# A change to a kernel

A Trainium2 kernel in raw Bass. Each change is traced through the code before it is run; then its result is given, and at the end why.

## The inputs

From the reference program:

~~~python
D_MODEL = 1024
BATCH = 1
SEQ = 512
DEPTH = 4
N_MIXERS = 3
N_A_LAYERS = (DEPTH + 2) // 3
N_B_LAYERS = (DEPTH + 1) // 3
N_C_LAYERS = DEPTH // 3
NORM_EPS = 1e-6
NEG_BIG = -1e30
LB_FLOOR = 1e-30
A_WIDTH = D_MODEL
A_HEAD_DIM = 128
A_HEADS = A_WIDTH // A_HEAD_DIM
A_CHUNK = 64
B_HEAD_DIM = 64
B_HEADS = D_MODEL // B_HEAD_DIM
B_WIDTH = B_HEADS * B_HEAD_DIM
DILATED_GROUPS = ((128, 1), (512, 4), (2048, 16))
B_N_GROUPS = len(DILATED_GROUPS)
ALIBI_MAX_EXP = 8.0
C_WIDTH = D_MODEL
C_CHUNK = 128
C_GROUPS = 8
C_GROUP_DIM = C_WIDTH // C_GROUPS
kernel_name = 'hybrid_hgrn2_dilated_gmlp'
_drawn_inputs = setup_inputs
def setup_inputs(seed: int = 0) -> dict:
    key = jax.random.key(seed)
    ks = jax.random.split(key, 16)
    nrm = jax.random.normal
    f32 = jnp.float32
    return {
        'x': nrm(ks[0], (BATCH, SEQ, D_MODEL), f32),
        'norm_w': 1.0 + 0.02 * nrm(ks[1], (DEPTH, D_MODEL), f32),
        'a_w_in': nrm(ks[2], (N_A_LAYERS, D_MODEL, 4 * A_WIDTH), f32) * D_MODEL ** -0.5,
        'a_lower_bounds': 0.1 * nrm(ks[3], (N_A_LAYERS, A_WIDTH), f32),
        'a_o_norm_w': 1.0 + 0.02 * nrm(ks[4], (N_A_LAYERS, A_HEAD_DIM), f32),
        'a_w_out': nrm(ks[5], (N_A_LAYERS, A_WIDTH, D_MODEL), f32) * A_WIDTH ** -0.5,
        'b_w_in': nrm(ks[6], (N_B_LAYERS, D_MODEL, (3 * B_N_GROUPS + 1) * B_WIDTH), f32) * D_MODEL ** -0.5,
        'b_q_norm_w': 1.0 + 0.02 * nrm(ks[7], (N_B_LAYERS, B_N_GROUPS, B_HEAD_DIM), f32),
        'b_k_norm_w': 1.0 + 0.02 * nrm(ks[8], (N_B_LAYERS, B_N_GROUPS, B_HEAD_DIM), f32),
        'b_w_out': nrm(ks[9], (N_B_LAYERS, B_WIDTH, D_MODEL), f32) * B_WIDTH ** -0.5,
        'c_w_in': nrm(ks[10], (N_C_LAYERS, D_MODEL, 3 * C_WIDTH), f32) * D_MODEL ** -0.5,
        'c_v_norm_w': 1.0 + 0.02 * nrm(ks[11], (N_C_LAYERS, C_WIDTH), f32),
        'c_v_norm_b': 0.02 * nrm(ks[12], (N_C_LAYERS, C_WIDTH), f32),
        'c_w_s': nrm(ks[13], (N_C_LAYERS, C_GROUPS, C_CHUNK, C_CHUNK), f32) * C_CHUNK ** -0.5,
        'c_b_s': 1.0 + 0.1 * nrm(ks[14], (N_C_LAYERS, C_GROUPS, C_CHUNK), f32),
        'c_w_out': nrm(ks[15], (N_C_LAYERS, C_WIDTH, D_MODEL), f32) * C_WIDTH ** -0.5,
    }
def setup_inputs(seed=0):
    import zlib
    import numpy as np
    out = dict(_drawn_inputs(seed))
    spreads = {}
    factors = {'a_lower_bounds': 8.0,
     'a_o_norm_w': 3.845,
     'b_q_norm_w': 8.0,
     'b_k_norm_w': 8.0,
     'c_v_norm_w': 8.0,
     'c_v_norm_b': 8.0}
    for name, (base, spread) in spreads.items():
        noise = np.random.default_rng([zlib.crc32(name.encode()), seed]).standard_normal(out[name].shape)
        drawn = base * np.exp(spread * noise) if base else spread * noise
        out[name] = __import__('jax').numpy.asarray(drawn.astype(out[name].dtype))
    for name, factor in factors.items():
        out[name] = (out[name] * factor).astype(out[name].dtype)
    return out
~~~

## The kernel

This version passes the check below. Parts that the changes do not touch are left out, as marked.

~~~python
from contextlib import ExitStack
import numpy as np
import concourse.bass as bass
from concourse import mybir
F32 = mybir.dt.float32
F32R = mybir.dt.float32r
U8 = mybir.dt.uint8
ALU = mybir.AluOpType
ACT = mybir.ActivationFunctionType
AX = mybir.AxisListType.X
P = 128
D = 1024
S = 512
KT = D // P
TT = S // P
HEADS = D // P
# ... lines 17 to 21 left out
A_PARTS = (1, 0, 2, 3)
B_PARTS = (0, 1, 3, 4, 2, 5, 8, 6, 7, 9)
B_RING = (0, 1, 4, 5, 2, 6, 7, 4, 5, 3)
A_CHUNKS, B_CHUNKS, OUT_CHUNKS = len(A_PARTS), len(B_PARTS), 8
# ... lines 26 to 31 left out
LEVELS = 7
QUADS = (2, 8, 32)
WINDOW = 32
WINDOWS = P // WINDOW
VISIT_ENDS = (WINDOWS, 2 * WINDOWS, 3 * WINDOWS, 4 * WINDOWS)
BLOCKS_OF = (((0, 0), (1, 0)), ((2, 0), (3, 0)), ((0, 1), (1, 1), (2, 1)), ((3, 1), (0, 2), (1, 2), (2, 2), (3, 2)))
# ... lines 38 to 47 stand in the diff
DIL = (1, 4, 16)
B_UNITS = 8
B_BANKS = B_UNITS + 2
V0_BANK, GATE_BANK = 4, 9
UNIT_BANK = (0, 1, 2, 3, 5, 6, 7, 8)
# ... lines 53 to 61 left out
LAYER_IN = (HEADS * A_CHUNKS, HEADS * B_CHUNKS, C_V_CHUNKS + C_UG_CHUNKS, HEADS * A_CHUNKS)
IN0 = [sum(LAYER_IN[:n]) + OUT_CHUNKS * n for n in range(4)]
# ... lines 64 to 77 left out
    last = C_V_CHUNKS + C_UG_CHUNKS - 2
# ... lines 79 to 82 left out
    ident = np.eye(P, dtype=np.float32)
# ... lines 84 to 89 left out
    at = 3 * WINDOW // 2
    for m in QUADS[:-1]:
        for blocks, back in (((1, 2, 3), 1), ((2, 3), 2), ((3,), 3)):
# ... lines 93 to 96 left out
    before = np.where(j >= i, j - i - P, MASKED)
# ... lines 98 to 106 left out
def build(nc, x, norm_w, a_w_in, a_lower_bounds, a_o_norm_w, a_w_out, b_w_in, b_q_norm_w, b_k_norm_w,
# ... lines 108 to 114 left out
    with ctx:
# ... lines 116 to 125 left out
        ident = sb("ident", [P, P])
# ... lines 127 to 135 left out
        def carve(start, *shape):
            n = int(np.prod(shape))
            assert start + n <= SCRATCH
            v = scratch[:, start:start + n]
            if len(shape) == 2:
                v = v.rearrange("p (a b) -> p a b", a=shape[0])
            if len(shape) == 3:
                v = v.rearrange("p (a b c) -> p a b c", a=shape[0], b=shape[1])
            return v, start + n
        zeros, ones_row = scratch[:, 0:P], scratch[0:1, P:2 * P]
# ... lines 146 to 152 stand in the diff
        a_gate, at = carve(at, 2, S)
# ... lines 154 to 160 stand in the diff
        a_ss, at = carve(at, 3, TT)
# ... lines 162 to 167 stand in the diff
        b_v0, at = carve(at, TT, P)
        b_sg, at = carve(at, S)
        b_g, at = carve(at, 2, S)
        b_lse, _ = carve(at, 2, S)
        b_s0, at = carve(at, 2, 2, 256)
        b_wt, _ = carve(at, 2, S)
        b_s1, at = carve(at, 2, 2, 256)
        b_s = (b_s0, b_s1)
        b_w, b_t = b_wt[:, 0], b_wt[:, 1]
        b_pt, at = carve(at, 2, S)
        b_p = (b_pt, b_qk[:, 0:2], b_pt, b_qk[:, 0:2])
        b_raw, at = carve(at, 3 * TT, 256)
        b_v, at = carve(at, 2, 2 * TT, P)
        b_vf, at = carve(at, S)
        b_sq, at = carve(at, S)
        b_dist, at = carve(at, 4 * P)
        b_d = b_lse[:, 0]
        b_ss, at = carve(at, 3 * TT * 4)
        b_rs, at = carve(at, 3 * TT * 4)
        b_m, at = carve(at, 4 * B_SLOTS)
        b_l, at = carve(at, 4 * B_SLOTS)
        b_rl, at = carve(at, 4 * B_SLOTS)
        b_lnl, at = carve(at, 4 * B_SLOTS)
        slope = sb("slope", [P, 48])
        at = 0
        c_v, at = carve(at, TT, D)
        c_base, at = carve(at, HEADS, P)
        c_ones, at = carve(at, P)
        c_ws, at = carve(at, HEADS, P)
        c_wt, at = carve(at, HEADS, P)
        c_bs, at = carve(at, HEADS, P)
        c_sp, at = carve(at, S)
        c_x2, at = carve(at, 2, S)
        c_z, at = carve(at, 2, S)
        c_u, at = carve(at, 2, S)
        c_g, at = carve(at, 2, S)
        c_st, at = carve(at, TT, 12)
        c_mv, at = carve(at, TT, 4)
        causal, at = carve(at, P)
        ps = [ctx.enter_context(nc.psum_tensor(f"ps{n}", [P, S], F32)) for n in (0, 1)]
        scores2 = ctx.enter_context(nc.psum_tensor("scores2", [P, 2 * S], F32))
        ps += [scores2[:, 0:S], scores2[:, S:2 * S]]
        ps += [ctx.enter_context(nc.psum_tensor(f"ps{n}", [P, S], F32)) for n in range(4, 8)]
        acc = ps[0:2]
        score = ps[2:4]
# ... lines 213 to 218 left out
        s_mask = sem("s_mask")
# ... lines 220 to 259 left out
        qk_done = sem("qk_done")
# ... lines 261 to 264 left out
        g_ready = sem("g_ready")
        sd_done = sem("sd_done")
        sd_spread = sem("sd_spread")
        kT_ready = sem("kT_ready")
# ... lines 269 to 271 left out
        keys_moved = sem("keys_moved")
        queries_moved = sem("queries_moved")
        far_done = sem("far_done")
        t_step = sem("t_step")
        rs_done = sem("rs_done")
        o_ready = sem("o_ready")
# ... lines 278 to 344 left out
        def static(v):
            return isinstance(v, int)
# ... lines 347 to 361 left out
        def h_banks(n, t):
            if t == 1:
                return score
# ... lines 365 to 370 stand in the diff
            return bank[:, k * 2 * P:(k + 1) * 2 * P]
        def by_token(tokens):
            return tokens.rearrange("p (a r) -> p r a", r=DIL[1])
        def by_residue(bank):
            return bank[:].rearrange("p (r a) -> p r a", r=DIL[1])
# ... lines 376 to 449 left out
        def _(pool):
            pool.dma_start(ident[:], c_ident).then_inc(s_ident, 16)
# ... lines 452 to 460 left out
            pool.dma_start(a_mask[:], c_masks).then_inc(s_mask, 16)
# ... lines 462 to 486 stand in the diff
                    layer_a(n // 3)
        @block.tensor
        def _(pe):
            def feature_step(bank, ring, k, tokens=slice(0, S)):
# ... lines 491 to 615 left out
            def layer_a(n, idx):
                H0 = HEADS * idx
                def body(j, par, proj, mix, end):
# ... lines 619 to 621 left out
                    later = not static(h) or h > H0
# ... lines 623 to 630 left out
                    def own_and_pairs():
                        pe.wait_ge(qk_done, h + 1)
                        if later:
                            pe.wait_ge(st_step, h * 3)
                        for at, wide in ((0, S), (S, S // 2)):
                            products = a_qk[:, at:at + wide].rearrange("p (t w c) -> p w t c", t=TT, w=WINDOWS)
                            for w in range(WINDOWS):
                                to = score[0][w * WINDOW:(w + 1) * WINDOW, at // 4:(at + wide) // 4]
                                last = nc.tensor.matmul(to, a_ones, products[:, w], start=True, stop=True)
                                if at:
# ... lines 641 to 674 stand in the diff
                        pe.wait_ge(keys_moved, h * LEVELS + LEVELS)
                        if later:
# ... lines 677 to 683 stand in the diff
                        pe.wait_ge(vT_done, h + 1)
                        pe.wait_ge(sd_done, h * KEPT + KEPT)
                        for t in range(TT - 1):
                            last = nc.tensor.matmul(score[0][:, t * P:(t + 1) * P], a_kt[:, t], a_vt[:, t],
                                                    start=True, stop=True)
                        last.then_inc(kv_ready, 1)
                    def values():
                        pe.wait_ge(sd_spread, h * SPREAD + SPREAD)
                        pe.wait_ge(st_step, h * 3 + 3)
                        if later:
                            pe.wait_ge(on_done, h)
                        for t in range(TT):
# ... lines 696 to 702 stand in the diff
                        pe.wait_ge(on_done, h)
# ... lines 704 to 708 left out
                    def bank_free(c):
                        first = static(i) and i == 0
                        if c == 0 and not first:
                            pe.wait_ge(v_act, i + H0)
# ... lines 713 to 718 left out
                    last_proj = static(i) and i == HEADS - 1
# ... lines 720 to 737 left out
                    def last_tile(*ks):
                        for k in ks:
                            if k == 0:
                                pe.wait_ge(sd_spread, h * SPREAD + SPREAD)
                            wide(n, k, (3,))
                    def second_tile(*ks):
                        for k in ks:
                            if k == 0:
                                pe.wait_ge(gate_done, h + 1)
                            wide(n, k, (1,))
# ... lines 748 to 766 stand in the diff
                        turn_k()
# ... lines 768 to 776 left out
                        return
# ... lines 778 to 786 stand in the diff
                    if last_proj:
                        for k in range(3):
                            steps[24 + k] = [lambda k=k: gate_bank(k)]
                    if end:
# ... lines 791 to 1053 left out
        def _(act):
# ... lines 1055 to 1130 left out
            def split_y(n, k):
                act.wait_ge(y_done, KT * n + k + 1)
                nc.scalar.activation(op_hi[:, k], y[:, k], ACT.Copy).then_inc(y_hi, 1)
# ... lines 1134 to 1138 left out
            def layer_a(n, idx):
                H0, A0, per = HEADS * idx, ACC0[n], len(A_PARTS)
                def body(j, par, proj, mix, end):
# ... lines 1142 to 1155 left out
                    if mix:
                        act.wait_ge(vT_ready, h + 1)
                        if later:
                            act.wait_ge(o_ready, h)
                        nc.scalar.activation(a_vt, turn[0][:].rearrange("p (t c) -> p t c", t=TT),
                                             ACT.Copy).then_inc(vT_done, 1)
                    def root(of):
                        act.wait_ge(oms_done, of + 1)
                        if not static(of) or of > 0:
                            act.wait_ge(rs_done, of)
                        nc.scalar.activation(a_ss[:, 1], a_ss[:, 0], ACT.Sqrt, scale=1.0 / P,
# ... lines 1167 to 1183 stand in the diff
                        last.then_inc(sd_spread, 1)
                    last_proj = static(i) and i == HEADS - 1
                    if mix and not proj:
# ... lines 1187 to 1196 stand in the diff
                                act.wait_ge(out_ready, OUT_UNITS * n)
                        else:
                            act.wait_ge(acc_ready, i * 4 + A0)
                        ring = a_last_ring if static(i) and i == HEADS - 1 else a_ring
                        split_chunks(IN0[n], per, j, par, (2, 3), ring)
                        act.wait_ge(acc_ready, i * 4 + (A0 + 1))
                        if not (static(i) and i < 2):
                            act.wait_ge(g_ready, i * G_STEPS + G_STEPS * (H0 - 1))
                        if not (static(i) and i + H0 == 0):
                            act.wait_ge(kf_done, i + H0)
                        nc.scalar.activation(a_t[:, par, 0:S], acc[0][:], ACT.Sigmoid)
                        nc.scalar.activation(a_sig[:, 2], acc[0][:], ACT.Sigmoid, scale=-1.0).then_inc(f_act, 1)
# ... lines 1209 to 1221 stand in the diff
                            split_chunks(IN0[n], per, j if par == 0 else j + 1, 1 - par, (0, 1), a_ring)
                    if mix:
                        act.wait_ge(kT_ready, h + 1)
                        if later:
# ... lines 1226 to 1335 left out
                    def gate():
                        act.wait_ge(acc_ready, i * B_BANKS + (B0 + B_BANKS))
                        if not (static(i) and i < 2):
                            act.wait_ge(bg_done, i - 1)
                        nc.scalar.activation(by_token(b_g[:, par]), by_residue(acc[1]), ACT.Copy).then_inc(bgate_done, 1)
# ... lines 1341 to 1497 left out
        def _(dve):
# ... lines 1499 to 1502 left out
            def split_lo_chunk(n0, per, j, par, c, rings):
                split_lo(landed(n0, per, j, par, c)[0], rings(par, c), chunk(n0, per, j, par, c))
            def split_lo_out(n, c):
                split_lo((OUT0[n] + c) % RAW, OUT_RING[c], OUT0[n] + c)
# ... lines 1507 to 1545 left out
            def split_y(n, k):
                dve.wait_ge(y_hi, KT * n + k + 1)
                nc.vector.tensor_tensor(op_lo[:, k], y[:, k], op_hi[:, k].bitcast(F32),
                                        ALU.subtract).then_inc(y_lo, 1)
# ... lines 1550 to 1607 left out
            def layer_a(n, idx):
                H0 = HEADS * idx
# ... lines 1610 to 1613 left out
                def body(j, par, proj, mix, end):
                    i = j * 2 + par
# ... lines 1616 to 1621 stand in the diff
                    def forget():
                        dve.wait_ge(f_act, i + (H0 + 1))
                        one_minus, floor = bound[:, 1, idx, bass.ds(i, 1)], bound[:, 0, idx, bass.ds(i, 1)]
                        nc.vector.tensor_scalar(a_t[:, par, 0:S], a_t[:, par, 0:S], one_minus, floor, ALU.mult, ALU.add)
                        nc.vector.tensor_scalar(a_k[:, par], a_sig[:, 2], one_minus, None, ALU.mult).then_inc(kf_done, 1)
                        dve.wait_ge(kf_done, i + (H0 + 1))
                    def decays(which):
                        for s in which:
                            size = S >> s
                            at = 2 * S - 2 * size
                            pairs = a_t[:, par, at:at + size].rearrange("p (b u) -> p b u", u=2)
                            nc.vector.tensor_tensor(a_t[:, par, at + size:at + size + size // 2],
                                                    pairs[:, :, 0], pairs[:, :, 1], ALU.mult).then_inc(t_step, 1)
                            dve.wait_ge(t_step, i * LEVELS + (LEVELS * H0 + s + 1))
                    def query():
                        dve.wait_ge(q_act, i + (H0 + 1))
                        nc.vector.tensor_tensor(a_q[:, par], acc[1][:], a_sig[:, 0], ALU.mult).then_inc(q_done, 1)
                    def products():
                        q, k = a_q[:, par], a_k[:, par]
                        dve.wait_ge(q_done, i + (H0 + 1))
                        nc.vector.tensor_tensor(a_qk[:, 0:S], q, k, ALU.mult)
                        nc.vector.tensor_tensor(q, q, a_t[:, par, 0:S], ALU.mult).then_inc(qf_done, 1)
                    def pair_products():
                        q, k = a_q[:, par], a_k[:, par]
                        dve.wait_ge(qf_done, i + (H0 + 1))
                        nc.vector.tensor_tensor(a_qk[:, S:], q.rearrange("p (b u) -> p b u", u=2)[:, :, 1],
                                                k.rearrange("p (b u) -> p b u", u=2)[:, :, 0],
# ... lines 1649 to 1694 stand in the diff
                        nc.vector.copy_predicated(a_sw, mask, of).then_inc(sd_done, 1)
                    def keep_pairs():
                        to = a_sw.rearrange("p t (b u) -> p t b u", u=2)[:, :, :, 1]
                        mask = a_mask[:, WINDOW:3 * WINDOW // 2].unsqueeze(1).to_broadcast([P, TT, WINDOW // 2])
                        of = score[0][:, P:3 * P // 2].rearrange("p (t b) -> p t b", t=TT)
                        nc.vector.copy_predicated(to, mask, of).then_inc(sd_done, 1)
                    def keep_quad(r, back):
# ... lines 1702 to 1709 stand in the diff
                        nc.vector.copy_predicated(to, mask.unsqueeze(1).to_broadcast([P, TT, nb, wide]),
                                                  of).then_inc(sd_done, 1)
                    def carry():
                        dve.wait_ge(kv_ready, h + 1)
                        if later:
                            dve.wait_ge(o_ready, h)
                        nc.vector.tensor_copy(a_st[:, 0], score[0][:, 0:P]).then_inc(st_step, 1)
                        for t in (1, 2):
                            dve.wait_ge(st_step, h * 3 + t)
                            decay = a_t[:, prev, 2 * S - 8 + t:2 * S - 7 + t]
# ... lines 1720 to 1722 left out
                    def o_squares(of):
                        dve.wait_ge(sq_done, of + 1)
                        nc.vector.tensor_reduce(a_ss[:, 0], a_sq, AX, ALU.add).then_inc(oms_done, 1)
                    def o_norm(of):
                        dve.wait_ge(oroot_done, of + 1)
                        nc.vector.reciprocal(a_ss[:, 2], a_ss[:, 1]).then_inc(rs_done, 1)
                        dve.wait_ge(rs_done, of + 1)
                        if not static(of) or of > H0:
                            dve.wait_ge(oT_ready, of)
                        nc.vector.tensor_tensor(a_on, obank[:].rearrange("p (t c) -> p t c", t=TT),
                                                a_ss[:, 2].unsqueeze(2).to_broadcast([P, TT, P]),
                                                ALU.mult).then_inc(on_done, 1)
                    def into_y():
                        dve.wait_ge(oT_ready, h)
                        nc.vector.scalar_tensor_tensor(y[:, i - 2], turn[1][:], vec[:, 16 + idx:17 + idx],
# ... lines 1738 to 1848 stand in the diff
                dve.wait_ge(s_dist, 16)
                def body(j, par, proj, mix, end):
                    i = j * 2 + par
                    h = i - 1
                    prev = 1 - par
                    later = not static(h) or h > 0
                    def unit(u):
                        bank = acc[UNIT_BANK[u] % 2]
# ... lines 1857 to 1956 left out
                    def gate():
                        dve.wait_ge(sg_done, h + 1)
                        nc.vector.tensor_tensor(b_sg, b_sg, b_g[:, prev], ALU.mult).then_inc(bg_done, 1)
                    def into_y():
                        dve.wait_ge(mg_sub, h + 1)
                        dve.wait_ge(w_sig, h + 1)
                        nc.vector.tensor_tensor(b_d, b_d, b_w, ALU.mult).then_inc(mg_mul, 1)
                        dve.wait_ge(mg_mul, h + 1)
                        nc.vector.tensor_tensor(b_d, b_d, b_t, ALU.add).then_inc(mg_add, 1)
                        dve.wait_ge(mg_add, h + 1)
                        dve.wait_ge(bg_done, h + 1)
                        nc.vector.tensor_tensor(y[:, h], b_d, b_sg, ALU.mult).then_inc(y_done, 1)
# ... lines 1969 to 2168 left out
~~~

## The check

Each version is built for the chip and then run in the instruction-level simulator with its race detector on. The run must end, and the outputs must be finite and agree with the reference within bounds. A version can fail by a data race, a semaphore race, a deadlock, NaN or inf, wrong values, a read of memory that it has not written, or a refusal by the build. The simulator fills memory that was never written with NaN and refuses most reads of bytes that still belong to an earlier tile.

## Change 1, to the kernel above

~~~diff
--- before.py
+++ after.py
@@ -38,10 +38,12 @@
 BLOCK_ORDER = ((0, 0), (1, 0), (2, 0), (3, 0), (2, 1), (3, 1), (3, 2), (0, 1), (1, 1), (2, 2), (3, 3), (3, 4))
 G_STEPS = VISIT_ENDS[-1]
 KEPT = 2 + 3 * (len(QUADS) - 1)
+MOVES = 5
 SPREAD = 2
 QUAD_MASK = 3 * WINDOW // 2
+QUAD_AT = ((1, 0), (0, 192), (1, 192))
 MASKS = WINDOW + WINDOW // 2 + QUAD_MASK * (len(QUADS) - 1)
-SCRATCH = 15024
+SCRATCH = 15664
 SMALL_CONSTANTS = 10
 GELU_SCALE = 2 * (2 / np.pi) ** 0.5
 MASKED = -3e38
@@ -146,7 +148,7 @@
         at = 0
         a_qq, at = carve(at, 6, S)
         a_qq = a_qq.rearrange("p (h x) s -> p h x s", h=2)
-        a_q, a_far, a_farthest = a_qq[:, :, 0], a_qq[:, :, 1], a_qq[:, :, 2]
+        a_q, a_k12 = a_qq[:, :, 0], a_qq[:, :, 2]
         a_k, at = carve(at, 2, S)
         a_t, at = carve(at, 2, 2 * S)
         a_v, at = carve(at, 2, S)
@@ -154,7 +156,6 @@
         a_sig, at = carve(at, 3, S)
         a_vt, at = carve(at, TT, P)
         a_sd, at = carve(at, TT, P)
-        a_kt, at = carve(at, 3, P)
         a_st, at = carve(at, 3, P)
         a_sq, at = carve(at, TT, P)
         a_on, at = carve(at, TT, P)
@@ -162,6 +163,9 @@
         a_qk, at = carve(at, S + S // 2)
         a_sw, at = carve(at, TT, WINDOW)
         a_ones, at = carve(at, WINDOW)
+        a_q1, at = carve(at, 2, S)
+        a_q2, at = carve(at, 3, S)
+        a_kt = a_q2[:, 1, 0:3 * P].rearrange("p (t c) -> p t c", t=3)
         a_mask = sb("a_mask", [P, MASKS], U8)
         at = 0
         b_qk, at = carve(at, 6, S)
@@ -365,6 +369,13 @@
             if t == 2:
                 return (obank, spare)
             return turn
+        def q_level(r, side):
+            return (a_qq[:, side], a_q1, a_q2)[r]
+        def k_level(r, side):
+            return (a_k[:, side], a_k12[:, 0], a_k12[:, 1])[r]
+        def totals(side, m, u):
+            start = 2 * S - 2 * S // m
+            return a_t[:, side, start:start + S // m].rearrange("p (b u) -> p b u", u=u)
         def keys_from(u):
             return P if u == 0 else 0
         def slot_half(bank, k):
@@ -462,25 +473,41 @@
             def layer_a(idx):
                 H0 = HEADS * idx
                 def body(j, par, proj, mix, end):
-                    h = j * 2 + par + (H0 - 1)
-                    prev = 1 - par
-                    def move_keys(n):
+                    head = j * 2 + par + H0
+                    def move_keys(n, k):
                         m = 1 << n
                         nb = S // (2 * m)
-                        start = 2 * S - 2 * S // m
-                        decay = a_t[:, prev, start:start + 2 * nb].rearrange("p (b u) -> p b u", u=2)[:, :, 1]
-                        k = a_k[:, prev].rearrange("p (b u m) -> p b u m", u=2, m=m)[:, :, 0, :]
-                        if n:
-                            pool.wait_ge(keys_moved, h * LEVELS + n)
-                        nc.gpsimd.tensor_tensor(k, k, decay.unsqueeze(2).to_broadcast([P, nb, m]),
+                        k = k.rearrange("p (b u m) -> p b u m", u=2, m=m)[:, :, 0, :]
+                        nc.gpsimd.tensor_tensor(k, k, totals(par, m, 2)[:, :, 1].unsqueeze(2).to_broadcast([P, nb, m]),
                                                 ALU.mult).then_inc(keys_moved, 1)
-                    if mix:
-                        pool.wait_ge(qk_done, h + 1)
-                        move_keys(0)
-                        for r in range(len(QUADS)):
-                            pool.wait_ge(g_ready, h * G_STEPS + VISIT_ENDS[1 + r])
-                            move_keys(2 * r + 1)
-                            move_keys(2 * r + 2)
+                    def next_keys(r):
+                        m = QUADS[r]
+                        nb = S // (4 * m)
+                        pool.wait_ge(keys_moved, head * LEVELS + 2 * r + 1)
+                        k, to = (k_level(x, par).rearrange("p (b u m) -> p b u m", u=4, m=m) for x in (r, r + 1))
+                        near = totals(par, m, 4).rearrange("p b (v u) -> p b v u", u=2)[:, :, :, 1]
+                        far = totals(par, 2 * m, 2)[:, :, 1].unsqueeze(2).to_broadcast([P, nb, m])
+                        nc.gpsimd.tensor_tensor(to[:, :, 3], k[:, :, 3],
+                                                a_ones[:, 0:m].unsqueeze(1).to_broadcast([P, nb, m]), ALU.mult)
+                        nc.gpsimd.tensor_tensor(to[:, :, 1], k[:, :, 1], far, ALU.mult)
+                        nc.gpsimd.tensor_tensor(to[:, :, 2], k[:, :, 2],
+                                                near[:, :, 1].unsqueeze(2).to_broadcast([P, nb, m]), ALU.mult)
+                        nc.gpsimd.tensor_tensor(to[:, :, 0], k[:, :, 0],
+                                                near[:, :, 0].unsqueeze(2).to_broadcast([P, nb, m]),
+                                                ALU.mult).then_inc(keys_moved, 1)
+                        pool.wait_ge(keys_moved, head * LEVELS + 2 * r + 2)
+                        nc.gpsimd.tensor_tensor(to[:, :, 0], to[:, :, 0], far, ALU.mult).then_inc(keys_moved, 1)
+                    if proj:
+                        pool.wait_ge(qk_done, head + 1)
+                        move_keys(0, a_k[:, par])
+                        next_keys(0)
+                        if head:
+                            pool.wait_ge(kT_ready, head)
+                        next_keys(1)
+                        pool.wait_ge(g_ready, head * G_STEPS + VISIT_ENDS[3])
+                        for n in (5, 6):
+                            pool.wait_ge(keys_moved, head * LEVELS + n)
+                            move_keys(n, k_level(2, par))
                 iterations(body)
             for n in range(layers):
                 if n % 3 == 0:
@@ -641,34 +668,33 @@
                                     last.then_inc(g_ready, 1)
                     def quad_scores(r):
                         m = QUADS[r]
-                        bank = score[(r + 1) % 2]
                         pe.wait_ge(far_done, h * 6 + 2 * r + 2)
                         pe.wait_ge(keys_moved, h * LEVELS + 2 * r + 1)
                         if r == 0 and later:
                             pe.wait_ge(sd_spread, h * SPREAD)
-                        if r:
-                            pe.wait_ge(sd_done, h * KEPT + (2, 5)[r - 1])
+                        queries, of_keys = q_level(r, prev), k_level(r, prev)
                         if m == WINDOW:
-                            ends = [0] * WINDOWS
+                            ends = [QUAD_AT[r][1]] * WINDOWS
                             for group, n in BLOCK_ORDER:
                                 t, w = BLOCKS_OF[group][n]
                                 keys = slice(t * P + w * m, t * P + (w + 1) * m)
                                 start, wide = ends[group], (3 - w) * m
                                 ends[group] += wide
-                                last = nc.tensor.matmul(bank[group * m:(group + 1) * m, start:start + wide],
-                                                        a_k[:, prev, keys],
-                                                        a_qq[:, prev, 0:3 - w, keys.start + m:keys.stop + m],
+                                last = nc.tensor.matmul(score[1][group * m:(group + 1) * m, start:start + wide],
+                                                        of_keys[:, keys],
+                                                        queries[:, 0:3 - w, keys.start + m:keys.stop + m],
                                                         start=True, stop=True)
                                 if n + 1 == len(BLOCKS_OF[group]):
                                     last.then_inc(g_ready, 1)
                             return
+                        bank, at = score[QUAD_AT[r][0]], QUAD_AT[r][1]
                         for t in range(TT):
                             for w in range(WINDOWS):
                                 rows = slice(w * WINDOW, (w + 1) * WINDOW)
                                 keys = slice(t * P + w * WINDOW, t * P + (w + 1) * WINDOW)
-                                of = a_qq[:, prev, 0:2, keys].rearrange("p x (h c) -> p x h c", c=4 * m)[:, :, :, m:]
-                                to = bank[rows, t * 48:t * 48 + 48]
-                                last = nc.tensor.matmul(to, a_k[:, prev, keys], of, start=True, stop=True)
+                                of = queries[:, 0:2, keys].rearrange("p x (h c) -> p x h c", c=4 * m)[:, :, :, m:]
+                                to = bank[rows, at + t * 48:at + t * 48 + 48]
+                                last = nc.tensor.matmul(to, of_keys[:, keys], of, start=True, stop=True)
                                 if t == TT - 1:
                                     last.then_inc(g_ready, 1)
                     def turn_k():
@@ -677,7 +703,7 @@
                             pe.wait_ge(kT_done, h)
                         for t in range(TT - 1):
                             last = nc.tensor.transpose(spare[:, t * P:(t + 1) * P],
-                                                       a_k[:, prev, t * P:(t + 1) * P], ident[:])
+                                                       k_level(2, prev)[:, t * P:(t + 1) * P], ident[:])
                         last.then_inc(kT_ready, 1)
                     def states():
                         pe.wait_ge(kT_done, h + 1)
@@ -696,7 +722,7 @@
                             to = obank[:, t * P:(t + 1) * P]
                             last = nc.tensor.matmul(to, a_sd[:, t], a_vt[:, t], start=True, stop=(t == 0))
                             if t:
-                                last = nc.tensor.matmul(to, a_q[:, prev, t * P:(t + 1) * P], a_st[:, t - 1],
+                                last = nc.tensor.matmul(to, a_q2[:, 0, t * P:(t + 1) * P], a_st[:, t - 1],
                                                         start=False, stop=True)
                         last.then_inc(o_ready, 1)
                     def turn_o():
@@ -748,19 +774,20 @@
                     def second_half(*ks):
                         for k in ks:
                             wide(n, k, (2, 3))
+                    def scores():
+                        own_and_pairs()
+                        for r in range(len(QUADS)):
+                            quad_scores(r)
                     if mix and not proj:
-                        own_and_pairs()
-                        quad_scores(0)
+                        scores()
                         turn_v()
                         gate_bank(3, 4, 5, 6, 7)
-                        quad_scores(1)
                         first_tile(0, 1)
                         second_tile(0, 1)
                         first_tile(2)
                         second_tile(2)
                         first_tile(3)
                         second_tile(3)
-                        quad_scores(2)
                         first_tile(4)
                         second_tile(4)
                         first_tile(5)
@@ -778,9 +805,7 @@
                     steps = {}
                     if mix:
                         steps[1] = [turn_v]
-                        for r, at in ((0, 4), (1, 11), (2, 17)):
-                            steps[at] = [lambda r=r: quad_scores(r)]
-                        steps[4].insert(0, own_and_pairs)
+                        steps[6] = [scores]
                         steps[21] = [turn_k]
                         steps[23] = [states]
                         steps[27] = [values]
@@ -1167,17 +1192,18 @@
                                              bias=eps[:]).then_inc(oroot_done, 1)
                     def spread_windows():
                         act.wait_ge(sd_done, h * KEPT + KEPT)
-                        if later:
-                            act.wait_ge(o_ready, h)
                         for w in range(WINDOWS):
                             of = slice(w * WINDOW, (w + 1) * WINDOW)
                             last = nc.scalar.activation(a_sd[of, :, of], a_sw[of], ACT.Copy)
                         last.then_inc(sd_spread, 1)
                     def keep_blocks():
                         act.wait_ge(g_ready, h * G_STEPS + G_STEPS)
+                        if later:
+                            act.wait_ge(o_ready, h)
                         for group, tiles, w, at in ((0, slice(0, 2), 0, 0), (1, slice(2, 4), 0, 0), (2, slice(0, 3), 1, 0),
                                                     (3, slice(3, 4), 1, 0), (3, slice(0, 4), 2, 64)):
                             wide, count = (3 - w) * WINDOW, tiles.stop - tiles.start
+                            at += QUAD_AT[-1][1]
                             of = score[1][group * WINDOW:(group + 1) * WINDOW, at:at + count * wide]
                             last = nc.scalar.activation(a_sd[w * WINDOW:(w + 1) * WINDOW, tiles, (w + 1) * WINDOW:],
                                                         of.rearrange("p (t c) -> p t c", t=count), ACT.Copy)
@@ -1187,10 +1213,10 @@
                         freed_y(0, 1, 2)
                         gate_sigmoid()
                         freed_y(3, 4, 5)
+                        keep_blocks()
                         root(h - 1)
                         split_out(n, (4,))
                         spread_windows()
-                        keep_blocks()
                     if proj:
                         if static(i) and i == 0:
                             if n:
@@ -1209,13 +1235,12 @@
                         if last_proj:
                             split_out(n, (0,))
                         if mix:
+                            keep_blocks()
                             spread_windows()
                         act.wait_ge(acc_ready, i * 4 + (A0 + 2))
                         if not (static(i) and i + H0 == 0):
                             act.wait_ge(q_done, i + H0)
                         nc.scalar.activation(a_sig[:, 0], acc[1][:], ACT.Sigmoid).then_inc(q_act, 1)
-                        if mix:
-                            keep_blocks()
                         if last_proj:
                             split_out(n, (1,))
                         else:
@@ -1616,6 +1641,7 @@
                     h = i + (H0 - 1)
                     prev = 1 - par
                     later = not static(h) or h > H0
+                    head = i + H0
                     def gate():
                         dve.wait_ge(g_act, h + 1)
                         nc.vector.tensor_tensor(a_gate[:, prev], acc[1][:], a_sig[:, 1], ALU.mult).then_inc(gate_done, 1)
@@ -1649,46 +1675,52 @@
                                                 ALU.mult).then_inc(qk_done, 1)
                     def taken(g):
                         dve.wait_ge(g_ready, h * G_STEPS + VISIT_ENDS[g])
-                    def move_queries(n):
+                    def kept(count):
+                        dve.wait_ge(sd_done, h * KEPT + count)
+                    def move_queries(n, q, of, side, before):
                         m = 1 << n
                         nb = S // (2 * m)
-                        start = 2 * S - 2 * S // m
-                        decay = a_t[:, prev, start:start + 2 * nb].rearrange("p (b u) -> p b u", u=2)[:, :, 0]
-                        q = a_q[:, prev].rearrange("p (b u m) -> p b u m", u=2, m=m)[:, :, 1, :]
-                        nc.vector.tensor_tensor(q, q, decay.unsqueeze(2).to_broadcast([P, nb, m]),
+                        if before:
+                            dve.wait_ge(queries_moved, of * MOVES + before)
+                        q = q.rearrange("p (b u m) -> p b u m", u=2, m=m)[:, :, 1, :]
+                        nc.vector.tensor_tensor(q, q, totals(side, m, 2)[:, :, 0].unsqueeze(2).to_broadcast([P, nb, m]),
                                                 ALU.mult).then_inc(queries_moved, 1)
-                    def moved(n):
-                        dve.wait_ge(queries_moved, h * LEVELS + n)
-                    def kept(count):
-                        dve.wait_ge(sd_done, h * KEPT + count)
                     def far_queries(r):
                         m = QUADS[r]
                         nb = S // (4 * m)
-                        start = 2 * S - 2 * S // m
-                        decay = a_t[:, prev, start:start + 4 * nb].rearrange("p (b u) -> p b u", u=4)
-                        q = a_q[:, prev].rearrange("p (b u m) -> p b u m", u=4, m=m)
-                        far = a_far[:, prev].rearrange("p (b u m) -> p b u m", u=4, m=m)
-                        moved(2 * r + 1)
-                        to = slice(2, 4) if m < WINDOW else slice(1, 3)
-                        nc.vector.tensor_tensor(far[:, :, to], q[:, :, 2:4],
-                                                decay[:, :, 1:3].unsqueeze(3).to_broadcast([P, nb, 2, m]),
+                        dve.wait_ge(queries_moved, head * MOVES + r + 1)
+                        q, far = (q_level(r, par)[:, x].rearrange("p (b u m) -> p b u m", u=4, m=m) for x in range(2))
+                        nc.vector.tensor_tensor(far[:, :, 1:3], q[:, :, 2:4],
+                                                totals(par, m, 4)[:, :, 1:3].unsqueeze(3).to_broadcast([P, nb, 2, m]),
                                                 ALU.mult).then_inc(far_done, 1)
                     def farthest_queries(r):
                         m = QUADS[r]
                         nb = S // (4 * m)
-                        start = 2 * S - 2 * S // m
-                        decay = a_t[:, prev, start:start + 4 * nb].rearrange("p (b u) -> p b u", u=4)
-                        far = a_far[:, prev].rearrange("p (b u m) -> p b u m", u=4, m=m)
-                        dve.wait_ge(far_done, h * 6 + 2 * r + 1)
-                        to, of = far[:, :, 1], far[:, :, 3]
+                        far = q_level(r, par)[:, 1].rearrange("p (b u m) -> p b u m", u=4, m=m)
+                        dve.wait_ge(far_done, head * 6 + 2 * r + 1)
+                        to = far[:, :, 3]
                         if m == WINDOW:
-                            to, of = a_farthest[:, prev].rearrange("p (b u m) -> p b u m", u=4, m=m)[:, :, 1], far[:, :, 2]
-                        nc.vector.tensor_tensor(to, of,
-                                                decay[:, :, 1].unsqueeze(2).to_broadcast([P, nb, m]),
+                            to = a_q2[:, 2].rearrange("p (b u m) -> p b u m", u=4, m=m)[:, :, 1]
+                        nc.vector.tensor_tensor(to, far[:, :, 2],
+                                                totals(par, m, 4)[:, :, 1].unsqueeze(2).to_broadcast([P, nb, m]),
                                                 ALU.mult).then_inc(far_done, 1)
+                    def next_queries(r):
+                        m = QUADS[r]
+                        nb = S // (4 * m)
+                        q, far = (q_level(r, par)[:, x].rearrange("p (b u m) -> p b u m", u=4, m=m) for x in range(2))
+                        to = q_level(r + 1, par)[:, 0].rearrange("p (b u m) -> p b u m", u=4, m=m)
+                        first = totals(par, m, 4)[:, :, 0]
+                        if r == 1 and head:
+                            dve.wait_ge(o_ready, head)
+                        nc.vector.tensor_copy(to[:, :, 0], q[:, :, 0])
+                        nc.vector.tensor_tensor(to[:, :, 1], q[:, :, 1], first.unsqueeze(2).to_broadcast([P, nb, m]), ALU.mult)
+                        dve.wait_ge(far_done, head * 6 + 2 * r + 2)
+                        nc.vector.tensor_tensor(to[:, :, 2:4], far[:, :, 1:4:2],
+                                                first.unsqueeze(2).unsqueeze(3).to_broadcast([P, nb, 2, m]),
+                                                ALU.mult).then_inc(queries_moved, 1)
                     def spread_before():
                         if later:
-                            dve.wait_ge(sd_spread, h * SPREAD - 1)
+                            dve.wait_ge(sd_spread, h * SPREAD)
                     def keep_own():
                         mask = a_mask[:, 0:WINDOW].unsqueeze(1).to_broadcast([P, TT, WINDOW])
                         of = score[0][:, 0:P].rearrange("p (t c) -> p t c", t=TT)
@@ -1702,8 +1734,9 @@
                         m = QUADS[r]
                         nb = WINDOW // (4 * m)
                         to = a_sw.rearrange("p t (b c) -> p t b c", c=4 * m)[:, :, :, back * m:]
-                        of = score[(r + 1) % 2][:, 0:192].rearrange("p (t x b c) -> p t x b c", t=TT, x=2, b=nb)
-                        of = (of[:, :, 0], of[:, :, 1, :, m:], of[:, :, 1, :, 0:m])[back - 1]
+                        of = score[QUAD_AT[r][0]][:, QUAD_AT[r][1]:QUAD_AT[r][1] + 192]
+                        of = of.rearrange("p (t x b c) -> p t x b c", t=TT, x=2, b=nb)
+                        of = (of[:, :, 0], of[:, :, 1, :, 0:2 * m], of[:, :, 1, :, 2 * m:])[back - 1]
                         at = 3 * WINDOW // 2 + QUAD_MASK * r + (0, 24, 40)[back - 1]
                         wide = 4 * m - back * m
                         mask = a_mask[:, at:at + nb * wide].rearrange("p (b c) -> p b c", b=nb)
@@ -1738,111 +1771,104 @@
                                                        a_gate[:, par], ALU.mult, ALU.mult).then_inc(y_done, 1)
                     last_proj = static(i) and i == HEADS - 1
                     ring = a_last_ring if last_proj else a_ring
-                    if mix:
-                        move_queries(0)
-                        if static(h) and h == 0:
-                            dve.wait_ge(s_mask, 16)
-                        far_queries(0)
-                        farthest_queries(0)
-                        if proj:
-                            gate()
-                        else:
-                            split_lo_out(n, 2)
-                    if proj:
-                        split_lo_chunk(IN0[n], len(A_PARTS), j, par, 2, ring)
-                    if end and not (mix and not proj):
+                    def keep(*which):
+                        for n in which:
+                            if n:
+                                kept(n)
+                            if n == 0:
+                                keep_own()
+                            elif n == 1:
+                                keep_pairs()
+                            else:
+                                keep_quad((n - 2) // 3, (n - 2) % 3 + 1)
+                    if mix and not proj:
+                        split_lo_out(n, 2)
+                        split_lo_out(n, 3)
+                        split_y(n, 0)
+                        split_y(n, 1)
+                        spread_before()
+                        taken(2)
+                        keep(0)
+                        split_y(n, 2)
+                        keep(1)
+                        taken(3)
+                        keep(2, 3, 4)
+                        gate()
+                        split_y(n, 3)
+                        keep(5)
+                        move_queries(5, a_q2[:, 0], h, prev, 3)
+                        keep(6)
+                        move_queries(6, a_q2[:, 0], h, prev, 4)
+                        keep(7)
+                        o_squares(h - 1)
+                        split_y(n, 4)
+                        split_y(n, 5)
+                        o_norm(h - 1)
                         into_y()
-                    for r in range(len(QUADS)):
-                        if mix and r == 0:
-                            spread_before()
-                            taken(1)
-                            move_queries(1)
-                            keep_own()
-                            kept(1)
-                            moved(2)
-                            move_queries(2)
-                            keep_pairs()
-                            kept(2)
-                            far_queries(1)
-                            if proj:
-                                keep_quad(0, 1)
-                                kept(3)
-                            farthest_queries(1)
-                            if not proj:
-                                split_lo_out(n, 3)
-                                split_y(n, 0)
-                                keep_quad(0, 1)
-                                kept(3)
-                                split_y(n, 1)
-                            keep_quad(0, 2)
-                            kept(4)
-                            if not proj:
-                                gate()
-                            else:
-                                split_lo_chunk(IN0[n], len(A_PARTS), j, par, 3, ring)
-                            keep_quad(0, 3)
-                        elif mix:
-                            taken(1 + r)
-                            if r + 1 < len(QUADS):
-                                kept(2 + 3 * r)
-                            move_queries(2 * r + 1)
-                            if r + 1 < len(QUADS):
-                                keep_quad(r, 1)
-                                kept(3 + 3 * r)
-                            moved(2 * r + 2)
-                            move_queries(2 * r + 2)
-                            if r + 1 < len(QUADS):
-                                keep_quad(r, 2)
-                                kept(4 + 3 * r)
-                                far_queries(r + 1)
-                                keep_quad(r, 3)
-                                farthest_queries(r + 1)
-                            elif proj:
-                                query()
-                            else:
-                                o_norm(h - 1)
-                        if proj:
-                            if r == 0:
-                                if not mix:
-                                    split_lo_chunk(IN0[n], len(A_PARTS), j, par, 3, ring)
-                                if last_proj:
-                                    split_lo_out(n, 0)
-                            if r == 1:
-                                forget()
-                                decays((0, 1, 2))
-                            if r == 2:
-                                if not mix:
-                                    query()
-                                decays((3, 4))
-                        if mix and not proj:
-                            if r == 0:
-                                split_y(n, 2)
-                                split_y(n, 3)
-                            if r == 1:
-                                o_squares(h - 1)
-                                split_y(n, 4)
-                                split_y(n, 5)
-                            if r == 2:
-                                into_y()
-                    if proj:
-                        products()
-                        decays((5, 6))
-                    if proj:
-                        pair_products()
-                    if mix:
                         carry()
-                    if mix and not proj:
                         split_y(n, 6)
                         for c in (4, 5, 6):
                             split_lo_out(n, c)
+                        o_squares(h)
+                        o_norm(h)
+                        return
+                    if mix:
+                        gate()
+                    if proj:
+                        split_lo_chunk(IN0[n], len(A_PARTS), j, par, 2, ring)
+                    if end:
+                        into_y()
+                    if not proj:
+                        return
+                    if mix:
+                        if static(h) and h == 0:
+                            dve.wait_ge(s_mask, 16)
+                        spread_before()
+                        taken(2)
+                        keep(0)
+                    split_lo_chunk(IN0[n], len(A_PARTS), j, par, 3, ring)
+                    if mix:
+                        keep(1)
+                    if last_proj:
+                        split_lo_out(n, 0)
+                    forget()
+                    if mix:
+                        taken(3)
+                    for level in range(3):
+                        if mix:
+                            keep(2 + level)
+                        decays((level,))
+                    if mix:
+                        keep(5)
+                        move_queries(5, a_q2[:, 0], h, prev, 3)
+                        keep(6)
+                        move_queries(6, a_q2[:, 0], h, prev, 4)
+                        keep(7)
+                    query()
+                    decays((3, 4))
+                    products()
+                    decays((5, 6))
+                    pair_products()
+                    if mix:
+                        carry()
                     if last_proj:
                         split_lo_out(n, 1)
-                    elif proj:
+                    else:
                         for c in (0, 1):
                             split_lo_chunk(IN0[n], len(A_PARTS), j if par == 0 else j + 1, 1 - par, c, a_ring)
+                    move_queries(0, a_q[:, par], head, par, 0)
+                    far_queries(0)
+                    farthest_queries(0)
                     if mix and not last_proj:
                         o_squares(h)
+                    next_queries(0)
+                    if mix and not last_proj:
                         o_norm(h)
+                    for r in range(1, len(QUADS)):
+                        far_queries(r)
+                        farthest_queries(r)
+                        if r == 1:
+                            next_queries(1)
                 iterations(body)
             def layer_b(n):
                 B0 = ACC0[n]
~~~

### Trace

1. Hunks in order.
- Constants: `MOVES = 5`, `QUAD_AT = ((1, 0), (0, 192), (1, 192))`, `SCRATCH` 15024 to 15664.
- Carve: `a_far` and `a_farthest` go, `a_k12 = a_qq[:, :, 2]`, new `a_q1` (2×S) and `a_q2` (3×S), `a_kt` aliases `a_q2[:, 1, 0:384]`.
- Helpers `q_level`, `k_level`, `totals`.
- Pool: key moves run on `proj`, with new `next_keys`; semaphores `keys_moved`, `kT_ready`, `g_ready`.
- PE: `quad_scores` reads the level buffers and writes at `QUAD_AT`, `sd_done` waits removed; `turn_k` reads `a_k12[:, 1]`; `values` reads `a_q2[:, 0]`; all scores run in one step.
- ACT: the `o_ready` wait moves to `keep_blocks`, which now precedes `spread_windows`.
- DVE: `move_queries` counts by `MOVES`, new far layout, `next_queries`, `spread_before` threshold, new order.

2. Does the space fit? Old layer A carve: 3072+1024+2048+1024+1024+1536+512+512+384+384+512+512+12+768+128+32 = 13484. Removing 384 and adding 2560 gives 15660, within 15664. Growth is 2560 bytes per partition; the other `sb` sizes are left out, so no total can be formed.

3. Do the counts close? `keys_moved` per head: 1+2+2+2 = 7 = `LEVELS`. `queries_moved`: `move_queries(0)`, two `next_queries`, levels 5 and 6, so 5 = `MOVES`. For head 0 `far_queries` waits 1, 2, 3, and the level 5 and 6 moves wait 3 and 4 in trip i=1, ahead of head 1's first increment (value 6 = 1·5+1). `far_done` is 6, `sd_done` 8, `sd_spread` 2, `g_ready` 16. All agree with the constants.

4. Do the PSUM columns overlap? `score[0]`: own 0:128, pairs 128:192, r=1 at 192:384. `score[1]`: r=0 at 0:192, r=2 from 192 with group widths 192, 192, 192 and 64+4·32 = 192, ending at 384. `keep_blocks` reads `at` 192 and 256, matching. Every matmul has `start=True, stop=True`; the Trainium skill, "PSUM — Partial Sum Buffer", says such a flag clears bits and leaves data, so earlier columns survive.

5. Do PE and DVE meet in a bank? PE writes `score[0]` up to `g_ready` 12 and `score[1]` up to 16. `keep(0)`, `keep(1)` follow `taken(0+2)` = 12 and read `score[0]`; `keep(2..4)` follow `taken(3)` = 16. For the next head, `own_and_pairs` waits `st_step` h·3, after `carry`, and r=0 waits `sd_spread` h·2. PE against DVE is separated.

6. Do ACT and DVE meet in `score[1]`? `keep_blocks` waits `g_ready` `h * G_STEPS + G_STEPS` = 16 for h=0, the value of `taken(3)`, plus `o_ready` h when `later`. It reads `score[1][group*32:(group+1)*32, 192:384]`. `keep_quad(0, ·)` reads `score[1][:, 0:192]` on all partitions. ACT waits on `sd_done` only afterwards, in `spread_windows`. The DVE's `spread_before` waits `sd_spread` h·2, which belongs to the previous head. What precedes `keep_blocks` on ACT in trip i=1 is the `acc[0]` sigmoid with `f_act`; DVE runs `forget()` on `f_act`, then `taken(3)`, then `keep(2)`. Both engines are released by the same events, with no printed semaphore between them. The same PSUM page of the Trainium skill states that ScalarE and VectorE reads of one bank and quadrant collide even on disjoint columns. In the old code `keep_blocks` followed `spread_windows` and so `sd_done` 8. The bank conflict is unordered from h=0.

7. Is `a_q1` free when the next head writes it? `next_queries(0)` for head 1 (end of trip i=1) overwrites `a_q1[:, 0]`, read by PE `quad_scores(1)` for head 0. DVE passed `taken(3)` = 16 earlier in that trip, which covers those matmuls.

8. Is `a_q2[:, 1]` shared safely with `a_kt`? `far_queries(2)` for head 1 writes it after `next_queries(1)` waited `o_ready` 1, which follows `states`. The ACT write of `a_kt` for head h follows `kT_ready` h+1, incremented after `keys_moved` h·7+7, which Pool reaches only after `g_ready` 16. Both directions hold.

9. Who writes block 0 of the far rows? `far[:, :, 1:3]` and `far[:, :, 3]` are written, and PE reads `[:, :, :, m:]`, blocks 1 to 3. For r=2, t=0, w=0: columns 32:128 of x=0,1,2. In `a_q2[:, 1]` blocks 1, 2 come from `far_queries(2)`, but block 3 is not written because `to` is redirected; in `a_q2[:, 2]` only block 1 is written. The slice is `keys.start + m:keys.stop + m`, so the range above is wrong: it is 32:64, block w+1 only. w=0 reads block 1 for x=0..2, w=1 block 2 for x=0,1, w=2 block 3 for x=0. All of these are written.

10. Pool on `a_k12[:, 0]`: is `next_keys(0)` for head 1 ordered after PE's read for head 0? Pool waited `g_ready` 16 at the end of head 0's body, so yes. `next_keys(1)` waits `kT_ready` head before overwriting `a_k12[:, 1]`. PE `quad_scores(1)` for head 0 waits `keys_moved` 3, the final multiply of `next_keys(0)`; r=2 waits 5. Those match. PE r=0 reads `a_k` after value 1, and Pool only reads it afterwards. Inside `next_keys(1)` the wait is `keys_moved` 3 before reading. Operands are SBUF only, legal on GpSimd. `a_ones` is new on Pool; its writer is left out.

11. Does Pool's read of `a_t` follow its writer? `decays((5, 6))` precede `pair_products`, which raises `qk_done`, so `totals` are ready. `forget`'s overwrite two heads later is behind ACT's `g_ready` wait `(i + H0 - 1)·16`, the end of head i-2's scores. Pool's moves 5 and 6 of head i-2 read `a_t[:, par]` at the top levels after that value; `decays` rewrites them only in trip i, after `carry` of trip i-1, which follows `kv_ready` and `turn_k`. That closes it.

12. Is there a cycle? PE `scores` in trip 1 needs `far_done` 6, produced at the end of DVE trip 0 without a PE wait beyond projections. For head 1 `next_queries(1)` needs `o_ready` 1 from `values` at step 27 of trip 1, which needs `sd_spread` 2 and `carry`, both earlier. ACT's `keep_blocks` and `spread_windows` sit before `q_act`; `sd_done` 8 comes before `query()` on DVE. No cycle shows.

13. `spread_windows` lost its `o_ready` wait, but `keep_blocks` carries it and stands earlier on ACT. `values` reads `a_q2[:, 0]` after `st_step` 3, whose `carry` follows moves 5 and 6 and `keep(7)` on DVE.

14. Weighing: counts, space, layout and buffer reuse close. The finding of step 6 stands: ACT `keep_blocks` and DVE `keep_quad(0, ·)` read `score[1]` in the same quadrants with nothing between them, first in trip i=1 of the first layer. The forecast is a data race reported as a PSUM bank conflict.

Verdict before the run: it fails with a data race (chance of passing: 27 in 100).

### Result

The version failed with a data race.

~~~text
PsumBankConflict: PSUM bank conflict (core 0): DVE READ(scores2) and the earlier Activation READ(scores2) both use PSUM bank 3, partitions 0-31, and nothing orders them: the earlier instruction is Activation instruction #37 and engine DVE is only synchronized with Activation instructions through #36.
Prior Instruction I-9456 : ACT Activation wait:S[g_ready]>=16 out=[dt.float32@scratch_set+10272:[[15664, 32], [128, 2], [1, 96]]] in=[dt.float32@scores2_set+704:[[1024, 32], [1, 192]], 0, 1, 0] func=ActivationFunctionType.Copy 
Current Instruction I-11819 : DVE CopyPredicated wait:S[sd_done]>=2 out=[dt.float32@scratch_set+12942:[[15664, 128], [8, 16], [1, 6]]] in=[dt.uint8@a_mask_set+48:[[144, 128], [0, 4], [1, 24]], dt.float32@scores2_set+512:[[1024, 128], [48, 4], [1, 24]]]  update:S[sd_done]++1
~~~

## Trying a fix

Step 6 found this. PSUM bank 3 is `score[1]`: Activation #37, waiting `g_ready` 16, reads `scores2` at 704; the DVE copy at 512, waiting `sd_done` 2, is `keep(2)`. A repair can hold `keep_blocks` until `keep(2, 3, 4)` raise `sd_done` to 5.

~~~diff
--- before.py
+++ after.py
@@ -1199,4 +1199,5 @@
                     def keep_blocks():
                         act.wait_ge(g_ready, h * G_STEPS + G_STEPS)
+                        act.wait_ge(sd_done, h * KEPT + 5)
                         if later:
                             act.wait_ge(o_ready, h)
~~~

Count 5 means `keep(0)` to `keep(4)` are done; `keep(5)` to `keep(7)` read only `score[0]`, so ACT has `score[1]` alone. The projecting trips already wait for 8 directly afterwards, before `q_act`, so no new cycle arises there. In the last trip the wait now precedes `root(h - 1)`, whose `oms_done` follows `keep(7)` anyway. The main risk is a later fault that the first one hid. Chance of passing: 74 in 100.

The patched version passed the check.

The run confirms that `sd_done` 5 orders the two readers, deadlocks nothing and uncovers no second fault; the patched version was not run on a chip. The patch cures the fault. Five is the smallest count that covers `keep(4)`, so no surplus order is added. It gives up the overlap of the `keep_blocks` copies with keeps 2 to 4, while the change stays whole. Calling `spread_windows` ahead of `keep_blocks` again would order the same reads too, but it takes back a part of the change.

## Why change 1 failed

The rule comes from the Trainium skill, "PSUM — Partial Sum Buffer": two engines on one bank and quadrant collide, reads against reads and disjoint columns included. By that page a chip raises `PSUM_COLLISION` and the readers mostly get wrong data when the reads overlap in time (not run).

Besides the order through `spread_windows`, the old `quad_scores(2)` waited for `sd_done` `h * KEPT + 5` before its matmuls raised `g_ready` 16, which put keeps 2 to 4 ahead of `keep_blocks` a second time. The change removed both.

The trace in hindsight. Step 6 decided it, and it holds; it did not mention that the `sd_done` 5 wait removed from `quad_scores(2)`, listed in step 1, had ordered the same reads. Step 9 first wrote "columns 32:128"; the slice is 32:64, as that step then corrected. The message bears out the carve behind step 2: 10272 is `a_sd` at 10240 plus 32, and 12942 is `a_sw` at 12940 plus 2.

Step 8 rested on the left-out write of `a_kt`, step 10 on the left-out writer of `a_ones`. The patched version has the same `SCRATCH`, so the space doubt is settled. Step 13 closed move 6 against `values` on `st_step` 3, which a later DVE instruction, in `carry`, raises.

To carry over. When a change moves one engine's access to PSUM, read or write, ahead of a call it used to follow, list the waits that call carried, and any wait removed from the instructions whose semaphore releases the access. Then check that every access by another engine to the same bank and quadrant is still ordered with it, directly or through a chain of semaphores, even where both are reads and the columns are disjoint.
